# A change to a kernel

A Trainium2 kernel in raw Bass. Each change is traced through the code before it is run; then its result is given, and at the end why.

## The inputs

From the reference program:

~~~python
D_MODEL = 1024
BATCH = 1
SEQ = 256
DEPTH = 1
N_MIXERS = 4
RMS_EPS = 1e-6
N_MOD = 6
SB_HEADS = 16
SB_HEAD_DIM = D_MODEL // SB_HEADS
SB_QBLOCK = 128
GLA_HEADS = 4
GLA_DK = D_MODEL // (2 * GLA_HEADS)
GLA_DV = D_MODEL // GLA_HEADS
GLA_GATE_RANK = 16
GLA_GATE_TAU = 16.0
GLA_CHUNK = 64
GLA_IN = 2 * GLA_HEADS * GLA_DK + 2 * GLA_HEADS * GLA_DV + GLA_GATE_RANK
CONV_WIDTH = 3
DIL_PATTERNS = ((128, 1), (512, 4), (2048, 16))
DIL_GROUPS = len(DIL_PATTERNS)
DIL_HEADS = 8
DIL_HEAD_DIM = 64
DIL_QBLOCK = 128
MOE_GROUPS = 4
MOE_PER_GROUP = 8
MOE_EXPERTS = MOE_GROUPS * MOE_PER_GROUP
MOE_TOPK = 2
MOE_D_FF = D_MODEL // 2
MOE_BLOCK = 128
N_SB = (DEPTH + 3) // N_MIXERS
N_GLA = (DEPTH + 2) // N_MIXERS
N_CONV = (DEPTH + 1) // N_MIXERS
N_DIL = DEPTH // N_MIXERS
CHUNK = 64
M_HEADS = 4
M_HEAD_DIM = D_MODEL // M_HEADS
M_WIDTH = M_HEADS * M_HEAD_DIM
CONV_K = 4
SGU_BLOCK = 128
SGU_GROUPS = 4
SGU_WIDTH = D_MODEL
SGU_GROUP_DIM = SGU_WIDTH // SGU_GROUPS
def setup_inputs(seed=0):
    out = dict(first_inputs(seed))
    for name, value in second_inputs(seed + 1).items():
        if name != "x":
            out[name + "_2"] = value
    return out
def setup_inputs(seed=0):
    import zlib
    import numpy as np
    out = dict(_drawn_inputs(seed))
    spreads = {}
    factors = {'ada_b': 3.695,
     'norm_g': 4.145,
     'moe_b_grp': 8.0,
     'moe_b_exp': 8.0,
     'mlstm_conv_b_2': 8.0,
     'mlstm_b_igate_2': 200.0,
     'mlstm_head_norm_g_2': 4.508,
     'sgu_norm_g_2': 4.004,
     'sgu_norm_b_2': 30.099,
     'ffn2_norm_g_2': 3.111}
    for name, (base, spread) in spreads.items():
        noise = np.random.default_rng([zlib.crc32(name.encode()), seed]).standard_normal(out[name].shape)
        drawn = base * np.exp(spread * noise) if base else spread * noise
        out[name] = __import__('jax').numpy.asarray(drawn.astype(out[name].dtype))
    for name, factor in factors.items():
        out[name] = (out[name] * factor).astype(out[name].dtype)
    return out
~~~

## The kernel

This version passes the check below. Parts that the changes do not touch are left out, as marked.

~~~python
from contextlib import ExitStack
import concourse.bass as bass
from concourse import mybir
FP32 = mybir.dt.float32
INT32 = mybir.dt.int32
F32R = mybir.dt.float32r
ALU = mybir.AluOpType
ACT = mybir.ActivationFunctionType
AX = mybir.AxisListType.X
P = 128
D = 1024
T = 256
NT = T // P
KD = D // P
# ... lines 15 to 17 left out
HEADS, DH = 16, 64
BLK = 3 * P
GROUPS, EXPERTS, FF_E = 4, 32, 512
CAP = 32
EG = P // CAP
NEG = EXPERTS // EG
ROUNDS = T // CAP
KF_E = FF_E // P
FF = 2816
NF = FF // P
MH, MD = 4, 256
CONV_K = 4
SG, SGC = 4, 256
RING_A, RING_B = 6, 3
SLOT = 4096
UNITS_PER_GROUP = KD + KF_E
SPLITS = 3
HALF = SLOT // 2
PAIRS = HEADS // 2
SH1, SC1, G1, SH2, SC2, G2 = range(6)
# ... lines 38 to 41 left out
        self.uses, self.emptied, self.filled, self.turn = {}, [0] * 8, [0] * 8, 0
# ... lines 43 to 52 left out
        for tt in range(NT):
# ... lines 54 to 65 left out
        for tt in range(NT):
# ... lines 67 to 118 left out
        for tt in range(NT):
            plan.use(("mv", u, tt))
    for u in range(4):
        for tt in range(NT):
# ... lines 123 to 128 left out
        for tt in range(NT):
            plan.use(("mo", u, tt))
    for u in range(2):
        for tt in range(NT):
            plan.use(("mgm", u, tt))
    for tt in range(NT):
# ... lines 135 to 137 left out
        for tt in range(NT):
# ... lines 139 to 141 left out
        for tt in range(NT):
# ... lines 143 to 148 left out
        self.engine, self.sem, self.count = engine, sem, 0
# ... lines 150 to 153 left out
    def link(self, ins):
        self.engine.wait_ge(self.sem, self.step(ins))
    def wait(self, count):
        self.engine.wait_ge(self.sem, count)
def build_program(nc, x_in, c_in, ada_w, ada_b, norm_g, final_g, sb_w_in, sb_w_out, moe_w_grp, moe_b_grp,
# ... lines 159 to 163 left out
    with ctx:
# ... lines 165 to 181 left out
        def area(name, offset, *sizes, dt=FP32):
            return shaped(place(name, offset, [P, *sizes], dt)[0][:], sizes)
        def sem(name):
            return ctx.enter_context(nc.semaphore(name))
        BASE = -(-nc.sbuf_base // 64) * 64
        TAIL, TAIL_END, REST, REST_END = RING_B * SLOT, RING_A * SLOT, 32792, 53192
        at = [TAIL_END]
        x_at = at[0]
# ... lines 190 to 197 left out
        ones = sb("ones", [P, P])
# ... lines 199 to 201 left out
        iota = sb("iota", [P, EXPERTS])
        iotam = sb("iotam", [P, EXPERTS])
        ccol = sb("ccol", [P, 2, KD])
        ss = sb("ss", [P, 7, NT])
        eps = sb("eps", [P, 2])
        rs = sb("rs", [P, 7, NT])
        wr = sb("wr", [P, KD, GROUPS + EXPERTS])
        rbias = sb("rbias", [P, GROUPS + EXPERTS])
        gbias = sb("gbias", [P, 2 * MH])
        wif = sb("wif", [P, KD, 2 * MH])
        posm = sb("posm", [P, NT, EXPERTS])
# ... lines 213 to 219 left out
        rs_row = area("rs_row", REST + 2048, T)
        qkT = area("qkT", REST + 8192, 2 * KD, T)
        vtok = area("vtok", REST + 12288, NT, D)
# ... lines 223 to 229 stand in the diff
        ehTl = area("ehTl", x_at, KD, T, dt=F32R)
        xs = x.rearrange("p t d -> p (t d)").rearrange("p (k n) -> p k n", k=KD)
        oTh = area("oTh", REST, KD, T, dt=F32R)
# ... lines 233 to 237 left out
        spread = gain0[:, 640:896].rearrange("p (a n) -> p a n", a=2)
        adp = gain1.rearrange("p (a n) -> p a n", a=2)
        vec = area("vec", REST + 18944, 1456)
# ... lines 241 to 250 stand in the diff
        m_sel = area("m_sel", REST + 8192, NT, EG, CAP)
        m_wsel = area("m_wsel", REST + 8448, NT, EG, CAP)
        m_xT = area("m_xT", REST + 8704, KD, P)
        m_wT = area("m_wT", REST + 9728, NT, P)
        m_sg = area("m_sg", REST + 9984, FF_E)
        m_h = area("m_h", REST + 10496, FF_E)
        m_hT = area("m_hT", REST + 11008, KF_E, P)
        m_y = area("m_y", REST + 11520, D)
        route = area("route", REST + 14592, 704)
# ... lines 260 to 294 left out
        def slot_a(n):
            s = n % RING_A
            return ring[:, s * SLOT:(s + 1) * SLOT]
        def slot_b(n):
            s = n % RING_B
            return ring[:, s * SLOT:(s + 1) * SLOT]
# ... lines 301 to 306 stand in the diff
            "x_landed", "c_landed", "vectors_landed", "router_landed", "colrows_landed", "ws_landed", "if_landed",
            "gain_sg_landed", "out_stored"))
        gain_in = [sem(f"gain_landed{i}") for i in range(8)]
# ... lines 310 to 317 stand in the diff
        early_h, early_l, early_mid = sem("early_high"), sem("early_rest"), sem("early_half_used")
        hTh_s, split_h, split_l, mid_used = sem("hT_high"), sem("split_high"), sem("split_rest"), sem("half_used")
# ... lines 320 to 330 left out
        r_diff, r_exp, r_sel, r_done = sem("rt_diff"), sem("rt_exp"), sem("rt_selected"), sem("rt_done")
# ... lines 332 to 335 left out
        class Experts:
            def __init__(self, tag, credit):
                self.credit = credit
                self.used = sem(f"{tag}_used")
                self.sel, self.xa, self.xv, self.sg, self.h = (sem(f"{tag}_{n}") for n in (
# ... lines 341 to 346 left out
        main, over = Experts("moe", 0), Experts("over", RING_A)
        over_in = [sem(f"over{s}_in") for s in range(RING_A)]
        def await_unit_used(eng, unit):
            kind, u = unit[0], unit[1]
            if kind == "ada":
                eng.wait_ge(ada_used, 2 * ADA_ORDER.index(u) + unit[2] + 1)
            else:
                eng.wait_ge(early_l, 2 * (u + (6 if kind == "out" else 0) + 1))
# ... lines 355 to 358 left out
        def open_bank(pe, name):
            b, n, _ = uses[name]
            if n:
                pe.wait_ge(bank_free[b], n)
            return psum[:, b, :]
        def filled(ins, name):
            ins.then_inc(bank_full[uses[name][0]], 1)
        def await_full(eng, name, nth=1):
            b, _, f = uses[name]
            eng.wait_ge(bank_full[b], f + nth)
            return psum[:, b, :]
        def emptied(ins, name):
            ins.then_inc(bank_free[uses[name][0]], 1)
        def await_copied(eng, name):
            b, n, _ = uses[name]
# ... lines 374 to 379 left out
        def await_ada(eng, a):
            eng.wait_ge(ada_used, 2 * ADA_ORDER.index(a) + 2)
            return bank(("ada", a))
        units_a = [("ada", SC1, 0), ("ada", SC1, 1), ("qkv", 0), ("ada", SH1, 0), ("ada", SH1, 1)]
        units_a += [("qkv", j) for j in range(1, 6)]
# ... lines 385 to 390 stand in the diff
                     ("z", 0), ("z", 1), ("o", 0), ("o", 1), ("gm", 0), ("gm", 1), ("gs", 0), ("gs", 1)]
        n_in, n_out = FF // 256, -(-NF // 4)
# ... lines 393 to 395 left out
        at_b = {u: n for n, u in enumerate(units_b)}
# ... lines 397 to 423 left out
        def raw_half(h):
            n, i, _ = halves[h]
            unit, flat = units_b[n], slot_b(n)
# ... lines 427 to 430 left out
            return flat[:, i * HALF:(i + 1) * HALF]
        def split_half(h, part):
            unit, flat = units_b[halves[h][0]], part[h % SPLITS]
            if unit[0] == "in":
                return flat.rearrange("p (k w n) -> p k w n", k=KD, w=2)
            if unit[0] == "mix" and unit[1] in ("q", "k"):
                return flat.rearrange("p (k n) -> p k n", k=KD)
# ... lines 438 to 444 stand in the diff
            return h < 8 or h >= EARLY_QKV
        def early_raw(h):
            flat = slot_a(at_a[early_unit(h)])
            if by_feature(h):
                return flat.rearrange("p (k f n) -> p f k n", k=KD, f=2)[:, h % 2]
            return flat[:, (h % 2) * HALF:(h % 2 + 1) * HALF]
        def early_half(h, part):
            flat = part[early_buffer(h)]
            return by_k(flat) if by_feature(h) else flat
        def await_early_used(eng, h):
            if h < 8:
                await_full(eng, ("qk", h // 2, h % 2))
            elif h >= EARLY_QKV:
                await_full(eng, ("out", (h - EARLY_QKV) // 2, h % 2))
            elif h % 2 == 0:
                eng.wait_ge(early_mid, (h - 8) // 2 + 1)
            else:
                await_full(eng, ("v", h // 2 - 4, 1))
# ... lines 463 to 469 left out
        gate_v = moe_w_gate[0].rearrange("e (p k) n -> p e (k n)", k=KD)
        up_v = moe_w_up[0].rearrange("e (p k) n -> p e (k n)", k=KD)
        down_v = moe_w_down[0].rearrange("e (p k) n -> p e (k n)", k=KF_E)
        def by_k(flat, k=KD):
# ... lines 474 to 476 left out
        def _(sp):
            def load_k(slot, view, cols, landed):
                dst = by_k(slot)
# ... lines 480 to 484 left out
            def small_loads():
                with nc.allow_non_contiguous_dma(reason="36 router columns"):
                    sp.dma_start(wr[:, :, 0:GROUPS], moe_w_grp[0].rearrange("(k p) n -> p k n", p=P)).then_inc(rt_s, 16)
                    sp.dma_start(wr[:, :, GROUPS:], moe_w_exp[0].rearrange("(k p) n -> p k n", p=P)).then_inc(rt_s, 16)
                    sp.dma_start(wif, mixin_v[:, :, 4 * D:4 * D + 2 * MH]).then_inc(if_s, 16)
                sp.dma_start(rbias[:, 0:GROUPS], row(moe_b_grp[0])).then_inc(rt_s, 16)
                sp.dma_start(rbias[:, GROUPS:], row(moe_b_exp[0])).then_inc(rt_s, 16)
                sp.dma_start(gbias[:, 0:MH], row(b_igate[0])).then_inc(if_s, 16)
                sp.dma_start(gbias[:, MH:], row(b_fgate[0])).then_inc(if_s, 16)
                sp.dma_start(rows84[0:64, :], conv_w[0].rearrange("j (f p) -> (j f) p", p=P)).then_inc(colrow_s, 16)
                sp.dma_start(rows84[64:80, :], conv_b[0].rearrange("(f p) -> f p", p=P)).then_inc(colrow_s, 16)
                sp.dma_start(rows84[80:84, :], sgu_b_s[0]).then_inc(colrow_s, 16)
            for tt in range(NT):
                sp.dma_start(x[:, tt, :], x_in[0, P * tt:P * tt + P, :]).then_inc(x_in_s, 16)
            for n, unit in enumerate(units_a):
                if n == RING_A:
                    small_loads()
                if n >= RING_A:
                    await_unit_used(sp, units_a[n - RING_A])
                if unit[0] == "ada":
                    dst, (_, a, s) = by_k(slot_a(n), 4), unit
                    for i in range(2):
                        ks = slice(4 * s + 2 * i, 4 * s + 2 * i + 2)
                        sp.dma_start(dst[:, 2 * i:2 * i + 2, :], ada_v[:, ks, D * a:D * a + D])\
                          .then_inc(wa_in[n % RING_A], 16)
# ... lines 510 to 534 stand in the diff
            with sp.If(longest > CAP):
                sp.wait_ge(main.used, NEG * UNITS_PER_GROUP)
                with sp.Fori(0, ROUNDS - 1) as r:
                    with sp.If(longest > (r + 1) * CAP):
                        with sp.Fori(0, NEG) as g:
                            expert_units(0, g, r * NEG + g, over, over_in)
                    sp.end_ifs()
                sp.wait_ge(x_ready, NT)
            sp.end_ifs()
            done_a = NA + NEG * UNITS_PER_GROUP
            for n, unit in enumerate(units_b):
                if n < RING_B:
                    last = max(m for m in range(done_a) if m % RING_A == n)
                    sp.wait_ge(main.used, last - NA + 1)
                else:
                    sp.wait_ge(split_l, first_half[n - RING_B + 1])
                dst, s = slot_b(n), wb_in[n % RING_B]
                if unit[0] == "in":
                    view, j = ffin_v[unit[1]], unit[2]
                    dst = dst.rearrange("p (k w n) -> p k w n", k=KD, w=2)
                    for w in range(2):
                        lo = w * FF + 256 * j
                        sp.dma_start(dst[:, :, w, :], view[:, :, lo:lo + 256]).then_inc(s, 16)
                elif unit[0] == "down":
                    view, j = ffout_v[unit[1]], unit[2]
                    k = min(4, NF - 4 * j)
                    dst = dst.rearrange("p (k n) -> p k n", k=4)
# ... lines 562 to 569 left out
        def _(pool):
# ... lines 571 to 575 left out
            g.memset(ones, 1.0).then_inc(consts, 1)
# ... lines 577 to 579 left out
            g.affine_select(out=ident, in_=ident, compare_op=ALU.not_equal, fill=1.0, base=0,
                            pattern=[[-1, P]], channel_multiplier=1).then_inc(consts, 1)
            g.affine_select(out=neg_ge, in_=neg_ge, compare_op=ALU.is_ge, fill=0.0, base=0,
                            pattern=[[-1, P]], channel_multiplier=1).then_inc(consts, 1)
            g.affine_select(out=lt, in_=lt, compare_op=ALU.is_gt, fill=0.0, base=0,
                            pattern=[[1, P]], channel_multiplier=-1).then_inc(consts, 1)
            g.affine_select(out=le, in_=le, compare_op=ALU.is_ge, fill=0.0, base=0,
                            pattern=[[1, P]], channel_multiplier=-1).then_inc(consts, 1)
            g.affine_select(out=pick, in_=pick, compare_op=ALU.not_equal, fill=1.0, base=0,
                            pattern=[[-1, MH], [0, P]], channel_multiplier=1).then_inc(consts, 1)
# ... lines 590 to 596 stand in the diff
            def diag(t):
                return t.rearrange("p (b q) -> p b q", b=3)[:, 0::2, :]
            def keep_causal(m, done):
                g.affine_select(out=m, in_=m, compare_op=ALU.is_gt, fill=0.0, base=0,
                                pattern=[[0, 2], [1, P]], channel_multiplier=-1).then_inc(done, 1)
            for p in range(PAIRS + 1):
# ... lines 603 to 612 left out
            for h in range(MH):
                pool.wait_ge(d_s, h + 1)
                m = diag(decay[:, h, :])
                g.affine_select(out=m, in_=m, compare_op=ALU.is_ge, fill=0.0, base=0,
                                pattern=[[0, 2], [1, P]], channel_multiplier=-1).then_inc(dm_s, 1)
# ... lines 618 to 630 left out
        def _(act):
# ... lines 632 to 653 left out
            def root_of_variance(n, var):
                a.preload_act_table_set("sqrt_and_others")
                act.wait_ge(var_ready, n + 1)
                a.activation(var, var, ACT.Sqrt, bias=eps[:, 1:2]).then_inc(inv_ready, 1)
            def ada_part(n):
                a_ = ADA_ORDER[n]
                b = await_ada(act, a_)
                if n >= 2:
                    act.wait_ge(cols_s, n - 1)
                emptied(a.activation(adp[:, n % 2, :], b, ACT.Copy), ("ada", a_))
                await_copied(act, ("ada", a_))
# ... lines 665 to 673 left out
            emptied(a.activation(rs_row, b[:, 0:T], ACT.Sqrt, scale=1.0 / D, bias=eps[:, 0:1]), ("squares", 0))
            await_copied(act, ("squares", 0))
            act.sem_inc(root_s, 1)
# ... lines 677 to 690 stand in the diff
            early_high(0)
            early_high(1)
            ada_part(1)
            act.wait_ge(xs_s, 2)
            act.wait_ge(cols_s, 2)
            for c in range(KD):
                a.activation(ehTh[:, c, :], xs[:, c, :], ACT.Identity, bias=acol[:, SH1, c:c + 1]).then_inc(h_high, 1)
# ... lines 698 to 705 left out
            await_early_used(act, 11)
            a.preload_act_table_set("natural_log_exp_and_others")
            for p in range(PAIRS + 2):
                for h in (2 * p, 2 * p + 1):
                    if p < PAIRS:
                        s = att_az[:, h % 4, :]
                        b = await_full(act, ("z", h))
                        if h >= 4:
                            act.wait_ge(z_sp, h - 3)
# ... lines 715 to 724 stand in the diff
                        w = att_a[:, g % 4, :]
                        a.activation(w, w, ACT.Exp).then_inc(z_a, 1)
# ... lines 727 to 739 left out
            b = await_full(act, ("logits",))
            a.activation(rs2, b[:, 0:192].rearrange("p (t n) -> p t n", t=NT)[:, :, 64], ACT.Sqrt, scale=1.0 / D,
                         bias=eps[:, 0:1]).then_inc(root2_s, 1)
# ... lines 743 to 747 left out
            back(0)
            act.wait_ge(r_diff, 1)
# ... lines 750 to 756 stand in the diff
                for half in range(2):
                    b = bank(("T", 1, tt, half))
                    ins = a.activation(at_p[:, 64 * half:64 * half + 64, :], b.rearrange("t (p k) -> t p k", k=KD),
                                       ACT.Copy, scale=rs2[:, tt:tt + 1])
                    emptied(ins, ("T", 1, tt, half))
            def expert_copies(it, S):
                act.wait_ge(S.x_full, it + 1)
# ... lines 764 to 767 left out
                await_units(act, S, it, KD - 2)
                a.activation(m_sg, psum[:, 4, :], ACT.Silu).then_inc(S.sg, 1)
                act.wait_ge(S.hT_full, it + 1)
# ... lines 771 to 776 left out
            act.wait_ge(perm_s, 1)
# ... lines 778 to 790 left out
            def split_to(limit):
                while given[0] < min(limit, len(halves)):
# ... lines 793 to 800 left out
                    src, dst = raw_half(h), split_half(h, wh)
# ... lines 802 to 818 left out
            def ffn(n):
# ... lines 820 to 828 left out
                base = at_b["in", n, 0]
# ... lines 830 to 940 left out
        def _(dve):
# ... lines 942 to 973 left out
                emptied(v.tensor_copy(adp[:, n % 2, :], b), ("ada", a))
                await_copied(dve, ("ada", a))
                dve.sem_inc(part_s, 1)
            def ada_col(n):
                a = ADA_ORDER[n]
                b = await_full(dve, ("col", a))
                ins = v.tensor_tensor(acol[:, a, :], b[:, 0:KD], bias_col(a), ALU.add)
                emptied(ins, ("col", a))
                await_copied(dve, ("col", a))
                if a in (SC1, SC2):
                    dst, g = (g1n, vcol[:, 48:56]) if a == SC1 else (g2n, vcol[:, 56:64])
# ... lines 985 to 999 left out
            def early_rest(h):
                dve.wait_ge(early_h, h + 1)
                v.tensor_tensor(early_half(h, ewl), early_raw(h), early_half(h, ewh).bitcast(FP32), ALU.subtract)\
                 .then_inc(early_l, 1)
# ... lines 1004 to 1024 left out
            def softplus_head(h):
# ... lines 1026 to 1029 left out
                v.scalar_tensor_tensor(att_sp[:, h % 4, :], b[:, 0:BLK], 0.0, att_az[:, h % 4, :],
                                       ALU.max, ALU.add).then_inc(z_sp, 1)
            def router_columns():
                dve.wait_ge(rt_s, 64)
                v.tensor_tensor(wrp[:, :, 0:36], wr, g2n.unsqueeze(2).to_broadcast([P, KD, 36]), ALU.mult)\
                 .then_inc(wrp_s, 1)
                for i, col in enumerate((g2n, acol[:, SH2, :])):
# ... lines 1037 to 1044 stand in the diff
                dve.sem_inc(perm_s, 1)
            def weight_logs(g):
                b = await_full(dve, ("z", g), 2)
# ... lines 1048 to 1050 left out
            for p in range(PAIRS + 2):
                for i in range(2):
                    if 1 <= p <= PAIRS:
                        weight_logs(2 * p - 2 + i)
                    if p < PAIRS:
                        softplus_head(2 * p + i)
                if p in ADA_AT:
# ... lines 1058 to 1075 stand in the diff
                    for f in range(2):
                        c = 4 * u + 2 * i + f
                        ins = v.scalar_tensor_tensor(xT[:, c, :], b[:, T * f:T * f + T], acol[:, G1, c:c + 1], xT[:, c, :],
                                                     ALU.mult, ALU.add)
                        if f == 0:
                            ins.then_inc(x2_s, 1)
# ... lines 1082 to 1087 stand in the diff
            emptied(v.tensor_copy(lgT, b[0:96, 0:T]), ("router", 0))
            def rt(at, *shape):
                size = 1
                for n in shape:
                    size *= n
# ... lines 1093 to 1106 stand in the diff
            def wide8(s):
                return s.unsqueeze(3).to_broadcast([P, NT, GROUPS, EXPERTS // GROUPS])
            def by_group(s):
                return s.rearrange("p a (g e) -> p a g e", g=GROUPS)
            dve.wait_ge(root2_s, 1)
            v.reciprocal(rs2, rs2).then_inc(rs2_s, 1)
# ... lines 1113 to 1152 stand in the diff
            b = await_full(dve, ("router", 1))
            dve.wait_ge(r_sel, 1)
            link(v.tensor_reduce(cmax[0:1, :], b[0:1, 64:96], AX, ALU.max))
            v.tensor_copy(maxcount, cmax[0:1, :]).then_inc(r_done, 1)
            ins = v.scalar_tensor_tensor(posm, b[:, 0:64].rearrange("p (a n) -> p a n", a=NT), 1.0, chosen,
# ... lines 1158 to 1164 stand in the diff
                if S is over:
                    dve.wait_ge(S.steps, steps - 1)
                slots = iota[:, 0:CAP].unsqueeze(1).unsqueeze(1).to_broadcast([P, NT, EG, CAP])
                v.tensor_tensor(m_sel, slots, per_slot(posm), ALU.is_equal).then_inc(S.steps, 1)
                dve.wait_ge(S.steps, steps)
                v.tensor_tensor(m_wsel, m_sel, per_slot(gw), ALU.mult).then_inc(S.sel, 1)
                dve.wait_ge(S.x_full, it + 1)
# ... lines 1172 to 1175 left out
                dve.wait_ge(S.sg, it + 1)
                await_units(dve, S, it, KD)
                v.tensor_tensor(m_h.rearrange("p (c q) -> p q c", c=KF_E), m_sg.rearrange("p (q c) -> p q c", c=KF_E),
                                psum[:, 5, :].rearrange("p (q c) -> p q c", c=KF_E), ALU.mult).then_inc(S.h, 1)
                await_units(dve, S, it, UNITS_PER_GROUP)
                for half in range(2):
                    sl = slice(NB * half, NB * half + NB)
                    v.tensor_tensor(m_y[:, sl], psum[:, 6 + half, :], g2b[:, sl], ALU.mult).then_inc(S.y, 1)
                dve.wait_ge(S.c_full, it + 1)
# ... lines 1185 to 1229 left out
            def ffn(n):
# ... lines 1231 to 1242 left out
                base = at_b["in", n, 0]
# ... lines 1244 to 1277 left out
            def gates_in():
# ... lines 1279 to 1282 left out
                ins = v.tensor_tensor(gates, b[:, 0:16].rearrange("p (a n) -> p a n", a=NT),
# ... lines 1284 to 1459 left out
        def _(pe):
# ... lines 1461 to 1496 left out
            def split_feature_unit(names, take, src, ready=None):
                for name in names:
                    _, uh, ul, _ = take()
# ... lines 1500 to 1521 left out
            def ada(a, s):
                n = at_a["ada", a, s]
                pe.wait_ge(wa_in[n % RING_A], 32 * (n // RING_A + 1))
                w = by_k(slot_a(n), 4)
                b = open_bank(pe, ("ada", a)) if s == 0 else bank(("ada", a))
                for i in range(4):
                    for h in range(2):
                        e = 2 * h + i % 2
                        last = t.matmul(b[CAP * e:CAP * e + CAP, :], crep[:, 4 * s + i, :], w[:, i, NB * h:NB * h + NB],
                                        start=(s == 0 and i < 2), stop=(s == 1 and i >= 2))
                last.then_inc(ada_used, 1)
# ... lines 1533 to 1575 left out
            for p in range(PAIRS + 2):
# ... lines 1577 to 1596 left out
                if p >= 2:
# ... lines 1598 to 1604 left out
                    for g in (2 * n, 2 * n + 1):
                        po = DH * (g % 2)
                        last = t.matmul(b[po:po + DH, P:T], vtok[:, 1, DH * g:DH * g + DH], att_a[:, g % 4, T:BLK],
                                        start=False, stop=True)
# ... lines 1609 to 1632 stand in the diff
            def route_product(c):
                if c == 0:
                    pe.wait_ge(wrp_s, 1)
                    open_bank(pe, ("router", 0))
# ... lines 1637 to 1639 left out
                last = t.matmul(router[64:96, 0:T], ones[:, 0:CAP], sq2[:, c % 2, :], start=(c == 0), stop=(c == KD - 1))
                last.then_inc(ss2_s, 1)
                return last
# ... lines 1643 to 1648 stand in the diff
            b = open_bank(pe, ("logits",))
            await_copied(pe, ("router", 0))
            t.transpose(b[:, 0:96], lgT[:, 0:P], ident[0:96, 0:96])
            filled(t.transpose(b[:, 96:192], lgT[:, P:T], ident[0:96, 0:96]), ("logits",))
# ... lines 1653 to 1667 left out
            chosen = route[:, 560:560 + NT * EXPERTS].rearrange("p (a n) -> p a n", a=NT)
            b = open_bank(pe, ("router", 1))
            pe.wait_ge(r_sel, 1)
            t.matmul(b[:, 0:32], lt, chosen[:, 0, :], start=True, stop=True)
            t.matmul(b[:, 32:64], ones, chosen[:, 0, :], start=True, stop=False)
            t.matmul(b[:, 32:64], lt, chosen[:, 1, :], start=False, stop=True)
            t.matmul(b[:, 64:96], ones, chosen[:, 0, :], start=True, stop=False)
            last = t.matmul(b[:, 64:96], ones, chosen[:, 1, :], start=False, stop=True)
# ... lines 1676 to 1688 stand in the diff
                last.then_inc(S.x_full, 1)
                pe.wait_ge(S.xa, it + 1)
# ... lines 1691 to 1699 stand in the diff
                    for kk in range(4):
                        k = 4 * (u // 4) + kk
                        for e in range(EG):
                            last = t.matmul(psum[CAP * e:CAP * e + CAP, 4 + i, :], m_xT[:, k, CAP * e:CAP * e + CAP],
                                            w[e // 2][:, e % 2, kk, :], start=(k == 0), stop=(k == KD - 1))
                            if kk == 3 and e % 2 == 1:
                                last.then_inc(S.used, 1)
                pe.wait_ge(S.h, it + 1)
# ... lines 1708 to 1710 left out
                pe.wait_ge(S.hT, it + 1)
                for u in range(0, KF_E, 2):
                    w = two_slots(KD + u, 2)
                    for kk in range(2):
                        f = u + kk
                        for half in range(2):
                            for e in range(EG):
# ... lines 1718 to 1721 left out
                                if kk == 1 and half == 1 and e % 2 == 1:
                                    last.then_inc(S.used, 1)
                for half in range(2):
                    pe.wait_ge(S.y, 2 * it + (half + 1))
                    for tt in range(NT):
# ... lines 1727 to 1734 stand in the diff
                pe.sem_inc(over.used, RING_A)
# ... lines 1736 to 1742 stand in the diff
            transposes(2)
            pe.wait_ge(colrow_s, 48)
            b = open_bank(pe, ("cols",))
            filled(t.transpose(b[:, 0:84], rows84, ident[0:84, 0:84]), ("cols",))
            def ffn(n):
                for j in range(n_in):
                    banks = [open_bank(pe, (kind, n, j)) for kind in ("gate", "up")]
                    for f in range(2):
                        h, uh, ul, _ = next_half()
# ... lines 1752 to 1874 left out
def kernel(**inputs):
# ... lines 1876 to 1880 left out
    for name in _INS:
        a = np.ascontiguousarray(inputs[name])
        arrays[f"in_{name}_dram"] = a
        args.append(nc.dram_tensor(f"in_{name}_dram", a.shape, FP32, kind="ExternalInput").ap())
    args.append(nc.dram_tensor("out_0_dram", (1, T, D), FP32, kind="ExternalOutput").ap())
# ... lines 1886 to 1888 left out
~~~

## The check

Each version is built for the chip and then run in the instruction-level simulator with its race detector on. The run must end, and the outputs must be finite and agree with the reference within bounds. A version can fail by a data race, a semaphore race, a deadlock, NaN or inf, wrong values, a read of memory that it has not written, or a refusal by the build. The simulator fills memory that was never written with NaN and refuses most reads of bytes that still belong to an earlier tile. The race detector takes semaphore waits and drains, with what follows from them, as order. Queue order serves between TensorE's matmuls and transposes, except in the row-tile case below; on another engine it does not order a compute instruction's write after an earlier compute instruction's read, whatever the distance. It also counts as data races, when nothing orders them, two engines on one PSUM bank and 32-partition quadrant, reads included; two matmuls from different row tiles of one tiling mode into one bank and quadrant; and two Pool instructions in which different Q7 cores both read or both write the same 16 partitions, the cores being counted from each operand's start partition. A wait on an engine's compute instruction covers its earlier compute instructions. Most reads of SBUF or PSUM bytes last written under another tensor's name are refused, padding included.

## Change 1, to the kernel above

~~~diff
--- before.py
+++ after.py
@@ -223,7 +223,7 @@
         att_az = area("att_az", REST + 14336, 4, BLK)
         att_sp = area("att_sp", REST + 15872, 4, BLK)
         att_a = area("att_a", REST + 17408, 4, BLK)
-        early_at = [(REST + 14336, REST + 14336 + HALF), (REST + 4096, REST + 4096 + HALF), (REST + 10240, REST + 2048)]
+        early_at = [(REST + 14336, REST + 14336 + HALF), (REST + 4096, REST + 4096 + HALF), (x_at, REST + 2048)]
         ewh = [area(f"ewh{i}", early_at[i][0], HALF, dt=F32R) for i in range(3)]
         ewl = [area(f"ewl{i}", early_at[i][1], HALF, dt=F32R) for i in range(3)]
         ehTh = area("ehTh", REST, KD, T, dt=F32R)
@@ -241,10 +241,11 @@
         vcol, acol = vec[:, 0:64], vec[:, 64:112].rearrange("p (a n) -> p a n", a=6)
         g1n, g2n = vec[:, 112:120], vec[:, 120:128]
         wrp = vec[:, 128:640].rearrange("p (k n) -> p k n", k=KD)
-        rbias2, pm16, em8 = vec[:, 640:676], vec[:, 680:696], vec[:, 696:704]
-        expert_cols = vec[:, 704:720].rearrange("p (a n) -> p a n", a=2)
+        pm16, em8 = vec[:, 680:696], vec[:, 696:704]
         lgT = vec[0:96, 720:976]
-        rs2 = vec[:, 976:978]
+        shift_w = vec[:, 980:1268].rearrange("p (k n) -> p k n", k=KD)
+        shift_p = vec[:, 1268:1304]
+        expert_cols, rs2 = ccol, rs[:, 0, :]
         def bias_col(a):
             return vcol[:, KD * a:KD * a + KD]
         g2b = area("g2b", REST + 12544, D)
@@ -301,6 +302,7 @@
         bank_full = [sem(f"bank{b}_full") for b in range(8)]
         bank_free = [sem(f"bank{b}_free") for b in range(8)]
         wa_in = [sem(f"wa{s}_in") for s in range(RING_A)]
+        spare_in = [sem(f"spare{s}_in") for s in range(3)]
         wb_in = [sem(f"wb{s}_in") for s in range(RING_B)]
         consts = sem("consts")
         x_in_s, c_in_s, vec_in_s, rt_s, colrow_s, ws_s, if_s, gsg_s, out_s = (sem(n) for n in (
@@ -310,8 +312,8 @@
         part_s, ada_used, cols_s = sem("ada_copied"), sem("ada_unit_used"), sem("ada_columns")
         sq_s, root_s, xs_s, h_high, h_rest = (sem(n) for n in (
             "x_squared", "x_root", "x_scaled", "h_high", "h_rest"))
-        masks_s, wrp_s, spread_s, perm_s = (sem(n) for n in (
-            "masks", "router_scaled", "columns_spread", "expert_columns"))
+        bias_s, wrp_s, spread_s, perm_s = (sem(n) for n in (
+            "shift_summed", "router_scaled", "columns_spread", "expert_columns"))
         x2_s, sq2_s, ss2_s, root2_s, rs2_s = (sem(n) for n in (
             "x2_ready", "x2_squared", "x2_summed", "x2_root", "x2_rs"))
         oh_s = sem("att_o_high")
@@ -385,6 +387,17 @@
         units_a += [("ada", a, s) for a in (G1, SC2, SH2, G2) for s in range(2)] + [("out", j) for j in range(2)]
         at_a = {u: n for n, u in enumerate(units_a)}
         NA = len(units_a)
+        FIRST_ORDER = (0, 1, 2, 6, 3, 4, 5, 7, 8, 9, 10, 11)
+        spare = [area(f"spare{i}", REST + at, SLOT) for i, at in enumerate((4096, 0, 16304))]
+        def first_place(u):
+            if 6 <= u < 9:
+                return spare[u - 6], spare_in[u - 6], 32
+            n = NA + u if u < RING_A else NA + RING_A + {9: 0, 10: 2, 11: 3}[u]
+            return slot_a(n), wa_in[n % RING_A], 32 * (n // RING_A + 1)
+        def later_place(first, u, it, S, landed):
+            n = first + u
+            fewer = 32 if S is main and n % RING_A in ((NA + 1) % RING_A, (NA + 4) % RING_A, (NA + 5) % RING_A) else 0
+            return slot_a(n), landed[n % RING_A], it * 64 + (32 * (n // RING_A + 1) - fewer)
         mix_cols = {"q": 0, "k": D, "v": 2 * D, "o": 3 * D, "z": 4 * D + 2 * MH,
                     "gm": 6 * D + 2 * MH, "gs": 7 * D + 2 * MH}
         mix_units = [("q", 0), ("q", 1), ("k", 0), ("k", 1), ("v", 0), ("v", 1), ("z", 2), ("z", 3),
@@ -438,7 +451,7 @@
             return flat
         EARLY_QKV, EARLY = 12, 16
         def early_buffer(h):
-            return h % 2 if h < EARLY_QKV else (1, 2, 0, 1)[h - EARLY_QKV]
+            return h % 2 if h < EARLY_QKV else (1, 2, 0, 2)[h - EARLY_QKV]
         def early_unit(h):
             return ("qkv", h // 2) if h < EARLY_QKV else ("out", (h - EARLY_QKV) // 2)
         def by_feature(h):
@@ -510,25 +523,37 @@
                 else:
                     view = {"qkv": sbin_v, "out": sbout_v}[unit[0]]
                     load_k(slot_a(n), view, unit[1] * NB, wa_in[n % RING_A])
+            def expert_unit(u, g, dst, landed):
+                dst = dst.rearrange("p (e n) -> p e n", e=2)
+                if u < KD:
+                    view, lo = (gate_v, up_v)[u // 2 % 2], 4 * FF_E * (u // 4)
+                else:
+                    view, lo = down_v, 2 * D * ((u - KD) // 2)
+                for a in range(2):
+                    sp.dma_start(dst[:, a:a + 1, :],
+                                 view[:, bass.ds(g * EG + 2 * (u % 2) + a, 1), lo:lo + 2 * D]).then_inc(landed, 16)
             def expert_units(first, g, it, S, landed):
                 for u in range(UNITS_PER_GROUP):
                     n = first + u
-                    if S is main and isinstance(it, int) and u < RING_A:
-                        await_unit_used(sp, units_a[NA - RING_A + u])
-                    else:
-                        sp.wait_ge(S.used, it * UNITS_PER_GROUP + (u + 1 - RING_A + S.credit))
-                    dst = slot_a(n)
-                    s = landed[n % RING_A]
-                    dst = dst.rearrange("p (e n) -> p e n", e=2)
-                    if u < KD:
-                        view, lo = (gate_v, up_v)[u // 2 % 2], 4 * FF_E * (u // 4)
-                    else:
-                        view, lo = down_v, 2 * D * ((u - KD) // 2)
-                    for a in range(2):
-                        sp.dma_start(dst[:, a:a + 1, :],
-                                     view[:, bass.ds(g * EG + 2 * (u % 2) + a, 1), lo:lo + 2 * D]).then_inc(s, 16)
-            expert_units(NA, 0, 0, main, wa_in)
-            with sp.Fori(1, NEG) as g:
+                    sp.wait_ge(S.used, it * UNITS_PER_GROUP + (u + 1 - RING_A + S.credit))
+                    expert_unit(u, g, slot_a(n), landed[n % RING_A])
+            for u in FIRST_ORDER:
+                dst, landed, _ = first_place(u)
+                if u < RING_A:
+                    await_unit_used(sp, units_a[NA - RING_A + u])
+                elif u == 6:
+                    await_full(sp, ("out", 0, 0))
+                elif u == 7:
+                    await_full(sp, ("out", 1, 1))
+                elif u == 8:
+                    await_full(sp, ("logits",))
+                else:
+                    sp.wait_ge(main.used, {9: 1, 10: 3, 11: 4}[u])
+                expert_unit(u, 0, dst, landed)
+            for u in (1, 0, 2, 3, 4, 5, 6, 7, 8, 9, 10, 11):
+                sp.wait_ge(main.used, {1: 2, 0: 10, 2: 11, 3: 12, 4: 5, 5: 6}.get(u, UNITS_PER_GROUP + u + 1 - RING_A))
+                expert_unit(u, 1, slot_a(NA + u), wa_in[(NA + u) % RING_A])
+            with sp.Fori(2, NEG) as g:
                 expert_units(NA, g, g, main, wa_in)
             sp.wait_ge(r_done, 1)
             longest = sp.value_load(maxcount, min_val=0, max_val=T)
@@ -590,7 +615,7 @@
             for e in range(EG):
                 chain.link(g.affine_select(out=strip[:, e // 2, :], in_=strip[:, e // 2, :], compare_op=ALU.not_equal,
                                            fill=1.0, base=-CAP * e, pattern=[[0, P]], channel_multiplier=1))
-            g.iota(iota, pattern=[[1, EXPERTS]], base=0, channel_multiplier=0,
+            g.iota(iota, pattern=[[1, EXPERTS]], base=1, channel_multiplier=0,
                    allow_small_or_imprecise_dtypes=True).then_inc(consts, 1)
             g.iota(iotam, pattern=[[1, EXPERTS]], base=-64, channel_multiplier=0,
                    allow_small_or_imprecise_dtypes=True).then_inc(consts, 1)
@@ -677,14 +702,12 @@
             def early_high(h):
                 n = at_a[early_unit(h)]
                 act.wait_ge(wa_in[n % RING_A], 32 * (n // RING_A + 1))
-                if h == EARLY_QKV:
+                if h == EARLY_QKV or h == EARLY_QKV + 1:
                     await_early_used(act, EARLY_QKV - 1)
-                elif h == EARLY_QKV + 1:
-                    await_full(act, ("z", HEADS - 1))
                 elif h == EARLY_QKV + 2:
                     act.wait_ge(z_o, HEADS)
                 elif h == EARLY_QKV + 3:
-                    await_early_used(act, EARLY_QKV)
+                    await_early_used(act, EARLY_QKV + 1)
                 elif h >= 2:
                     await_early_used(act, h - 2)
                 a.activation(early_half(h, ewh), early_raw(h), ACT.Copy).then_inc(early_h, 1)
@@ -715,10 +738,8 @@
                         chain.link(a.activation(s, b[:, 0:BLK], ACT.Abs))
                         chain.link(a.activation(s, s, ACT.Exp, scale=-1.0))
                         a.activation(s, s, ACT.Ln, bias=1.0).then_inc(z_log, 1)
-                if p == PAIRS - 2:
-                    early_high(12)
-                if p == PAIRS:
-                    early_high(13)
+                if p in (4, 5):
+                    early_high(EARLY_QKV + p - 4)
                 for g in (2 * p - 2, 2 * p - 1):
                     if 1 <= p <= PAIRS:
                         await_copied(act, ("z", g))
@@ -750,7 +771,7 @@
             a.activation(route[:, 0:8], route[:, 0:8], ACT.Exp).then_inc(r_exp, 1)
             back(1)
             act.wait_ge(r_diff, 2)
-            a.activation(route[:, 64:128], route[:, 64:128], ACT.Exp).then_inc(r_exp, 1)
+            a.activation(route[:, 64:66], route[:, 64:66], ACT.Exp).then_inc(r_exp, 1)
             act.wait_ge(rs2_s, 1)
             for tt in range(NT):
                 at_p = hn[:, tt, :].rearrange("t (k p) -> t p k", k=KD)
@@ -1037,8 +1058,11 @@
                     v.tensor_tensor(spread[:, i, :].rearrange("p (k r) -> p k r", k=KD),
                                     col.unsqueeze(2).to_broadcast([P, KD, 16]),
                                     pm16.unsqueeze(1).to_broadcast([P, KD, 16]), ALU.mult).then_inc(spread_s, 1)
+                link(v.tensor_tensor(shift_w, wr, acol[:, SH2, :].unsqueeze(2).to_broadcast([P, KD, 36]), ALU.mult))
+                v.tensor_reduce(shift_p, shift_w.rearrange("p k n -> p n k"), AX, ALU.add).then_inc(bias_s, 1)
+            def router_bias():
                 b = await_full(dve, ("bias",))
-                emptied(v.tensor_tensor(rbias2, b[:, 0:36], rbias, ALU.add), ("bias",))
+                emptied(v.tensor_tensor(rbias, b[:, 0:36], rbias, ALU.add), ("bias",))
                 b = await_full(dve, ("perm",))
                 emptied(v.tensor_copy(expert_cols, b[:, 0:16].rearrange("p (a n) -> p a n", a=2)), ("perm",))
                 await_copied(dve, ("perm",))
@@ -1058,18 +1082,15 @@
                     ada_part(ADA_ORDER.index(ADA_AT[p]))
                 if p - 1 in ADA_AT:
                     ada_col(ADA_ORDER.index(ADA_AT[p - 1]))
-                if p == PAIRS - 2:
-                    early_rest(12)
-                if p == PAIRS - 1:
-                    router_columns()
-                if p == PAIRS:
-                    early_rest(13)
+                if p in (4, 5):
+                    early_rest(EARLY_QKV + p - 4)
                 if p >= 2:
                     n = p - 2
                     b = bank(("o", n))
                     dve.wait_ge(oh_s, n + 1)
                     emptied(v.tensor_tensor(oTl[:, n, :], b[:, 0:T], oTh[:, n, :].bitcast(FP32), ALU.subtract), ("o", n))
             early_rest(14)
+            router_columns()
             for u in range(2):
                 for i in range(2):
                     b = await_full(dve, ("out", u, i))
@@ -1082,6 +1103,8 @@
                         else:
                             emptied(ins, ("out", u, i))
                     if u == 0 and i == 0:
+                        router_bias()
+                    if u == 0 and i == 1:
                         early_rest(15)
             dve.wait_ge(ss2_s, KD)
             b = bank(("router", 0))
@@ -1093,14 +1116,13 @@
                 flat = route[:, at:at + size]
                 return flat if len(shape) == 1 else flat.rearrange("p (a b) -> p a b", a=shape[0])
             gl_e = rt(0, NT, GROUPS)
-            ex = rt(64, NT, EXPERTS)
+            e2 = rt(64, NT)
             logit = rt(128, NT, 36)
             gl, el = logit[:, :, 0:GROUPS], logit[:, :, GROUPS:]
-            ohg, t4, negm = rt(208, NT, GROUPS), rt(216, NT, GROUPS), rt(224, NT, GROUPS)
-            one_of = rt(240, NT, EXPERTS)
-            pm, t32 = rt(304, NT, EXPERTS), rt(368, NT, EXPERTS)
+            t4 = rt(216, NT, GROUPS)
+            masked, pm, t32 = (rt(at, NT, EXPERTS) for at in (240, 304, 368))
             oh1, oh2, chosen = rt(432, NT, EXPERTS), rt(496, NT, EXPERTS), rt(560, NT, EXPERTS)
-            gmax, gsum, emax, esum, idx, p1, p2, den = (rt(640 + 4 * n, NT) for n in range(8))
+            gmax, gsum, top1, top2, idx, p1, p2, den = (rt(640 + 4 * n, NT) for n in range(8))
             cmax = rt(700, 1)
             def wide(s, n):
                 return s.unsqueeze(2).to_broadcast([P, NT, n])
@@ -1113,40 +1135,33 @@
             dve.wait_ge(rs2_s, 1)
             b = bank(("logits",))
             for tt in range(NT):
-                ins = v.scalar_tensor_tensor(logit[:, tt, :], b[:, 96 * tt:96 * tt + 36], rs2[:, tt:tt + 1], rbias2,
+                ins = v.scalar_tensor_tensor(logit[:, tt, :], b[:, 96 * tt:96 * tt + 36], rs2[:, tt:tt + 1], rbias,
                                              ALU.mult, ALU.add)
             emptied(ins, ("logits",))
             await_copied(dve, ("logits",))
-            def first_max(dst, src, top, n, tmp):
-                link(v.tensor_reduce(top, src, AX, ALU.max))
+            def first_max(dst, src, top, n, tmp, op=ALU.is_equal):
+                index = iotam[:, 0:n].unsqueeze(1).to_broadcast([P, NT, n])
                 link(v.tensor_tensor(tmp, src, wide(top, n), ALU.is_equal))
-                link(v.tensor_tensor(tmp, tmp, iotam[:, 0:n].unsqueeze(1).to_broadcast([P, NT, n]), ALU.mult))
+                link(v.tensor_tensor(tmp, tmp, index, ALU.mult))
                 link(v.tensor_reduce(idx, tmp, AX, ALU.min))
-                link(v.tensor_tensor(dst, iotam[:, 0:n].unsqueeze(1).to_broadcast([P, NT, n]), wide(idx, n), ALU.is_equal))
+                link(v.tensor_tensor(dst, index, wide(idx, n), op))
             dve.wait_ge(consts, 11)
-            first_max(ohg, gl, gmax, GROUPS, t4)
+            link(v.tensor_reduce(gmax, gl, AX, ALU.max))
             v.tensor_tensor(gl_e, gl, wide(gmax, GROUPS), ALU.subtract).then_inc(r_diff, 1)
-            link(v.tensor_scalar(t4, ohg, -1.0, None, ALU.add))
-            link(v.tensor_scalar(negm, t4, 1e30, None, ALU.mult))
-            link(v.tensor_tensor(by_group(t32), by_group(el), wide8(negm), ALU.add))
-            link(v.tensor_reduce(emax, t32, AX, ALU.max))
-            v.tensor_tensor(ex, t32, wide(emax, EXPERTS), ALU.subtract).then_inc(r_diff, 1)
-            dve.wait_ge(r_exp, 1)
+            first_max(t4, gl, gmax, GROUPS, t4, ALU.not_equal)
+            link(v.scalar_tensor_tensor(by_group(masked), wide8(t4), -1e30, by_group(el), ALU.mult, ALU.add))
+            link(v.tensor_reduce(top1, masked, AX, ALU.max))
+            first_max(oh1, masked, top1, EXPERTS, t32)
+            link(v.scalar_tensor_tensor(pm, oh1, -2e30, masked, ALU.mult, ALU.add))
+            link(v.tensor_reduce(top2, pm, AX, ALU.max))
+            v.tensor_tensor(e2, top2, top1, ALU.subtract).then_inc(r_diff, 1)
+            first_max(oh2, pm, top2, EXPERTS, t32)
+            v.tensor_tensor(chosen, oh1, oh2, ALU.add).then_inc(r_sel, 1)
+            dve.wait_ge(r_exp, 2)
             link(v.tensor_reduce(gsum, gl_e, AX, ALU.add))
-            dve.wait_ge(r_exp, 2)
-            link(v.tensor_reduce(esum, ex, AX, ALU.add))
-            link(v.reciprocal(esum, esum))
-            link(v.tensor_tensor(one_of, ex, wide(esum, EXPERTS), ALU.mult))
-            link(v.tensor_tensor(by_group(pm), by_group(one_of), wide8(t4), ALU.add))
-            first_max(oh1, pm, p1, EXPERTS, t32)
-            link(v.scalar_tensor_tensor(pm, oh1, -4.0, pm, ALU.mult, ALU.add))
-            first_max(oh2, pm, p2, EXPERTS, t32)
-            v.tensor_tensor(chosen, oh1, oh2, ALU.add).then_inc(r_sel, 1)
-            link(v.tensor_tensor(den, p1, p2, ALU.add))
-            link(v.tensor_tensor(den, den, gsum, ALU.mult))
-            link(v.reciprocal(den, den))
-            link(v.tensor_tensor(p1, p1, den, ALU.mult))
-            link(v.tensor_tensor(p2, p2, den, ALU.mult))
+            link(v.scalar_tensor_tensor(den, e2, 1.0, gsum, ALU.add, ALU.mult))
+            link(v.reciprocal(p1, den))
+            link(v.tensor_tensor(p2, e2, p1, ALU.mult))
             link(v.tensor_tensor(gw, oh1, wide(p1, EXPERTS), ALU.mult))
             link(v.tensor_tensor(t32, oh2, wide(p2, EXPERTS), ALU.mult))
             link(v.tensor_tensor(gw, gw, t32, ALU.add))
@@ -1158,7 +1173,6 @@
                                          ALU.add, ALU.mult)
             emptied(ins, ("router", 1))
             await_copied(dve, ("router", 1))
-            link(v.tensor_scalar(posm, posm, -1.0, None, ALU.add))
             def expert_steps(g, it, S, steps):
                 def per_slot(t):
                     return t[:, :, bass.ds(g * EG, EG)].unsqueeze(3).to_broadcast([P, NT, EG, CAP])
@@ -1609,24 +1623,10 @@
                         last.then_inc(z_o, 1)
                 if p < 6:
                     ada(ADA_ORDER[2 + p // 2], p % 2)
-                if p == PAIRS:
-                    ada(G2, 0)
-                    ada(G2, 1)
+                if p >= PAIRS - 1 and p <= PAIRS:
+                    ada(G2, p - PAIRS + 1)
                 if p - 1 in ADA_AT:
                     ada_col(ADA_ORDER.index(ADA_AT[p - 1]))
-                if p == PAIRS - 1:
-                    pe.wait_ge(rt_s, 64)
-                    pe.wait_ge(cols_s, 5)
-                    b = open_bank(pe, ("bias",))
-                    for k in range(KD):
-                        last = t.matmul(b[:, 0:36], acol[:, SH2, k:k + 1].to_broadcast([P, P]), wr[:, k, :],
-                                        start=(k == 0), stop=(k == KD - 1))
-                    filled(last, ("bias",))
-                    b = open_bank(pe, ("perm",))
-                    pe.wait_ge(spread_s, 2)
-                    for i in range(2):
-                        last = t.matmul(b[:, KD * i:KD * i + KD], spread[:, i, :], em8, start=True, stop=True)
-                    filled(last, ("perm",))
             for p in range(KD):
                 await_copied(pe, ("o", p))
             router = bank(("router", 0))
@@ -1643,6 +1643,15 @@
             for n in range(5):
                 if n < 4:
                     split_feature_unit([("out", n // 2, n % 2)], next_early, (oTh, oTl))
+                if n == 0:
+                    pe.wait_ge(bias_s, 1)
+                    b = open_bank(pe, ("bias",))
+                    filled(t.matmul(b[:, 0:36], ones, shift_p, start=True, stop=True), ("bias",))
+                    pe.wait_ge(spread_s, 2)
+                    b = open_bank(pe, ("perm",))
+                    for i in range(2):
+                        last = t.matmul(b[:, KD * i:KD * i + KD], spread[:, i, :], em8, start=True, stop=True)
+                    filled(last, ("perm",))
                 if n:
                     route_product(2 * n - 2)
                     last = route_product(2 * n - 1)
@@ -1676,13 +1685,14 @@
             filled(last, ("router", 1))
             for name in [("T", 1, tt, i) for tt in range(NT) for i in range(2)] + [("logits",), ("router", 1)]:
                 await_copied(pe, name)
-            def expert_group(it, S, first, landed):
+            def expert_group(it, S, first, landed, steps):
                 pe.wait_ge(S.acc, it + 1)
-                pe.wait_ge(S.sel, it + 1)
+                pe.wait_ge(S.steps, steps)
                 for c in range(KD):
                     for tt in range(NT):
                         t.matmul(psum[:, c // 4, P * (c % 4):P * (c % 4) + P], hn[:, tt, P * c:P * c + P],
                                  m_sel[:, tt].rearrange("p e s -> p (e s)"), start=(tt == 0), stop=(tt == NT - 1))
+                pe.wait_ge(S.sel, it + 1)
                 for tt in range(NT):
                     last = t.transpose(psum[:, 3, P * tt:P * tt + P],
                                        m_wsel[:, tt].rearrange("p e s -> p (e s)"), ident)
@@ -1691,9 +1701,13 @@
                 pe.wait_ge(S.xv, it + 1)
                 def two_slots(u, rows):
                     both = []
-                    for n in (first + u, first + u + 1):
-                        pe.wait_ge(landed[n % RING_A], it * 64 + 32 * (n // RING_A + 1))
-                        both.append(slot_a(n).rearrange("p (e k n) -> p e k n", e=2, k=rows))
+                    for v in (u, u + 1):
+                        if S is main and isinstance(it, int):
+                            flat, s, count = first_place(v)
+                        else:
+                            flat, s, count = later_place(first, v, it, S, landed)
+                        pe.wait_ge(s, count)
+                        both.append(flat.rearrange("p (e k n) -> p e k n", e=2, k=rows))
                     return both
                 for u in range(0, KD, 2):
                     w, i = two_slots(u, 4), u // 2 % 2
@@ -1727,8 +1741,9 @@
                         last = t.matmul(psum[:, 2 * tt + half, :], m_wT[:, tt, :], m_y[:, NB * half:NB * half + NB],
                                         start=True, stop=True)
                 last.then_inc(S.c_full, 1)
-            with pe.Fori(0, NEG) as g:
-                expert_group(g, main, NA, wa_in)
+            expert_group(0, main, NA, wa_in, 1)
+            with pe.Fori(1, NEG) as g:
+                expert_group(g, main, NA, wa_in, g + 1)
             pe.wait_ge(r_done, 1)
             longest = pe.value_load(maxcount, min_val=0, max_val=T)
             with pe.If(longest > CAP):
@@ -1736,7 +1751,7 @@
                 with pe.Fori(0, ROUNDS - 1) as r:
                     with pe.If(longest > (r + 1) * CAP):
                         with pe.Fori(0, NEG) as g:
-                            expert_group(r * NEG + g, over, 0, over_in)
+                            expert_group(r * NEG + g, over, 0, over_in, r * (NEG + 1) + g + 2)
                     pe.end_ifs()
             pe.end_ifs()
             pe.wait_ge(main.acc, NEG + 1)
~~~

### Trace

1. The hunks in order.
 - `early_at[2]` high part moves from REST+10240 to `x_at`.
 - `rbias2` goes. `expert_cols` becomes `ccol`, and `rs2` becomes `rs[:, 0, :]`. `shift_w` (vec 980:1268) and `shift_p` (1268:1304) appear.
 - `spare_in` and `bias_s` are added, and `masks_s` goes.
 - `FIRST_ORDER`, three spare areas, `first_place` and `later_place` are added.
 - `early_buffer` becomes (1, 2, 0, 2).
 - SP issues groups 0 and 1 by hand, and the loop starts at 2.
 - `iota` base becomes 1, and the posm decrement goes.
 - ACT and DVE run early halves 12 and 13 at p = 4, 5. Half 15 waits for half 13. ACT's second Exp covers two columns.
 - DVE sums the shift itself. `router_columns` and `router_bias` move, and top-2 selection is rewritten.
 - PE splits `ada(G2, …)` over p = 7, 8, and moves bias and perm after out(0,0). `expert_group` waits `S.steps` and then `S.sel`, and group 0 leaves the loop.

2. Slots. `units_a` has 5+5+8+2 = 20 units, so NA = 20. First-group u = 0..5 are n = 20..25, in slots 2,3,4,5,0,1. Units 9, 10, 11 are n = 26, 28, 29, in slots 2, 4, 5. Does each overwrite wait long enough? `main.used` rises once per unit in order. Slot 2 held u=0 (wait 1), slot 4 held u=2 (wait 3), slot 5 held u=3 (wait 4). Each wait is exact.

3. Group 1. Slot 3 held u=1 (wait 2). Slot 2 held u=9 (wait 10). Slots 4 and 5 held u=10 and 11 (waits 11, 12). Slots 0 and 1 held u=4 and 5 (waits 5, 6). At u=6 the wait is 12+6+1-6 = 13, the completion of group 1's unit 0. From group 2 on, u=0 waits 24+0+1-6 = 19, which covers group 1's u=6 in slot 2. All hold.

4. Landed counts. Slot 3 had n = 3, 9, 15, so 96. Group 0 adds one unit (128) and group 1's u=1 makes 160. `later_place` gives 64+32·4-32 = 160. Slot 0 had four units (128), then 160, then 192; the formula gives 64+32·5-32 = 192. Slot 2 had 96, then 160 after two group-0 units, then 192; the formula gives 64+128 = 192. Each spare semaphore gets 32 once and is waited at 32. Can two units fill one count together? The next load of a slot waits for `used`, which follows PE's landed wait, so partial increments never mix.

5. SP liveness. Unit 6 waits for out(0,0) ahead of u=3. Nothing before out(0,0) needs u ≥ 3. The out units are n = 18, 19 and wait only for units 12, 13, the two SC2 units, which PE uses at p = 2, 3. So half 12 at p=4 and half 13 at p=5 can land. No cycle shows here.

6. Early buffers. Half 12 takes buffer 1 and half 13 buffer 2. ACT awaits half 11's use, ("v", 1, 1) full, so `ehTl` at `x_at` is dead. Half 14 uses buffer 0 after `z_o`. Half 15 reuses buffer 2 after out(0,1) full, which is half 13's reader. DVE reaches `early_rest(15)` after u=0, i=1, and PE needs it only at n=3. Does `oTl` live at `x_at`? Its line is left out. It cannot be at REST+2048, since the old half 13 wrote `ewl[2]` there while `oTl` was live. It might follow the q rows of `qkT` or lie elsewhere; the printed lines do not decide it.

7. Spare areas. Spare 0 (REST+4096..8192) covers buffer 1, whose last reader is out(0,0), since half 15 left it. Spare 1 (REST..4096) covers `oTh` and `ewl[2]`, last read by out(1,1), the event awaited. Spare 2 (REST+16304..20400) covers part of buffer 0, the attention tiles and `vec`. The logits wait covers `lgT` and `wrp`. `rs2`, `expert_cols` and the summed bias are what DVE and the experts still need, and all three have left `vec`. `route` ends at REST+15296, below it. Any later reader of `acol` for G2 is in unprinted lines.

8. Moved bias and perm. PE issues out(0,0), then waits `bias_s`. DVE produced it in `router_columns`, before waiting on out(0,0). DVE then runs `router_bias`, while PE goes on to out(0,1), which needs only half 13. So no cycle there. Could bank order break, with `uses` left as it was and bias now opened after `ada(G2, 0)` and out(0,0)? That depends on the left-out plan lines. A bank shared with a use that is planned after bias but now opened before it would hang; nothing printed shows one.

9. Removed PE waits. `rt_s` and `cols_s` went with the block. `shift_p` is made on DVE after its own `rt_s` wait of 64, and `bias_s` orders PE. `ones` times `shift_p` sums over partitions, the same bias as before. The in-place `rbias` write precedes perm's copy, and `await_copied(dve, ("perm",))` covers it before the logit read.

10. Router arithmetic. `t4` is 1 outside the chosen group, so `masked` is el or about -1e30. oh1 is the first maximum and `pm` lowers it by 2e30. e2 = exp(top2-top1); p1 = 1/((1+e2)·gsum) and p2 = e2·p1, the old normalized weights. The `r_exp` wait of 2 covers both Exp calls. `chosen` is read by DVE after `r_sel`. Each in-place step is linked.

11. The new `scalar_tensor_tensor` has three free dims. Is it legal? `t4` folds to 8×(step 0)8, `el` to 2×32 and the output to 64, so each pattern is at most 2-D once merged. The operands are SBUF fp32. The Trainium skill does not say what this instruction's layout allows.

12. posm is now position+1 for chosen tokens and 0 for the others; `iota` runs 1..32, so 0 never matches. Later rounds only lower it. `await_copied(dve, ("router", 1))` orders it without the removed link.

13. `S.steps`. For the overflow, round r begins with one increment, then one per group: r·9+1+(g+1) = r·(NEG+1)+g+2, PE's argument. Main gives g+1. `m_wsel` is still read only after `S.sel`, and `hn` is covered by the T-bank waits.

14. Weighing. Every printed count and order closes. Open are the home of `oTl`, the bank plan and the instruction's dims. The riskiest new access is PE's read of group 0 from spare 2 over `vec`, closed by `await_full(sp, ("logits",))` with `rs2`, `expert_cols` and the bias moved out. The forecast is a pass, with a deadlock over banks as the main alternative.

Verdict before the run: it passes the check (chance of passing: 66 in 100).

### Result

The version passed the check. It also gave the right result on a Trainium2 chip.

## Why change 1 passed

A near version failed with a semaphore race:

~~~text
SemaphoreRace: PE (I-4158) waits for semaphore $119 wa3_in >= 128, which can be met by SP (I-207) (incremented it to 112), SP (I-208) (incremented it to 128) and also by SP (I-213) (incremented it to 144), SP (I-214) (incremented it to 160): on hardware the wait may pass after either.
~~~

From that version to this one:

~~~diff
--- before.py
+++ after.py
@@ -303,4 +303,5 @@
         bank_free = [sem(f"bank{b}_free") for b in range(8)]
         wa_in = [sem(f"wa{s}_in") for s in range(RING_A)]
+        spare_in = [sem(f"spare{s}_in") for s in range(3)]
         wb_in = [sem(f"wb{s}_in") for s in range(RING_B)]
         consts = sem("consts")
@@ -390,8 +391,12 @@
         spare = [area(f"spare{i}", REST + at, SLOT) for i, at in enumerate((4096, 0, 16304))]
         def first_place(u):
-            if u < RING_A:
-                return NA + u, slot_a(NA + u)
-            n = NA + RING_A + {6: 1, 7: 4, 8: 5, 9: 0, 10: 2, 11: 3}[u]
-            return n, spare[u - 6] if u < 9 else slot_a(n)
+            if 6 <= u < 9:
+                return spare[u - 6], spare_in[u - 6], 32
+            n = NA + u if u < RING_A else NA + RING_A + {9: 0, 10: 2, 11: 3}[u]
+            return slot_a(n), wa_in[n % RING_A], 32 * (n // RING_A + 1)
+        def later_place(first, u, it, S, landed):
+            n = first + u
+            fewer = 32 if S is main and n % RING_A in ((NA + 1) % RING_A, (NA + 4) % RING_A, (NA + 5) % RING_A) else 0
+            return slot_a(n), landed[n % RING_A], it * 64 + (32 * (n // RING_A + 1) - fewer)
         mix_cols = {"q": 0, "k": D, "v": 2 * D, "o": 3 * D, "z": 4 * D + 2 * MH,
                     "gm": 6 * D + 2 * MH, "gs": 7 * D + 2 * MH}
@@ -534,5 +539,5 @@
                     expert_unit(u, g, slot_a(n), landed[n % RING_A])
             for u in FIRST_ORDER:
-                n, dst = first_place(u)
+                dst, landed, _ = first_place(u)
                 if u < RING_A:
                     await_unit_used(sp, units_a[NA - RING_A + u])
@@ -545,5 +550,5 @@
                 else:
                     sp.wait_ge(main.used, {9: 1, 10: 3, 11: 4}[u])
-                expert_unit(u, 0, dst, wa_in[n % RING_A])
+                expert_unit(u, 0, dst, landed)
             for u in (1, 0, 2, 3, 4, 5, 6, 7, 8, 9, 10, 11):
                 sp.wait_ge(main.used, {1: 2, 0: 10, 2: 11, 3: 12, 4: 5, 5: 6}.get(u, UNITS_PER_GROUP + u + 1 - RING_A))
@@ -1698,6 +1703,9 @@
                     both = []
                     for v in (u, u + 1):
-                        n, flat = first_place(v) if S is main and isinstance(it, int) else (first + v, slot_a(first + v))
-                        pe.wait_ge(landed[n % RING_A], it * 64 + 32 * (n // RING_A + 1))
+                        if S is main and isinstance(it, int):
+                            flat, s, count = first_place(v)
+                        else:
+                            flat, s, count = later_place(first, v, it, S, landed)
+                        pe.wait_ge(s, count)
                         both.append(flat.rearrange("p (e k n) -> p e k n", e=2, k=rows))
                     return both
~~~

The risky point is the load of first-group unit 6. `FIRST_ORDER` issues it soon after unit 1, and its only own wait is `await_full(sp, ("out", 0, 0))`, which shows neither that PE has passed unit 1's landed wait nor that unit 1's load has landed.

In the near version `first_place` gave unit 6 the number 27, so its two DMAs raised `wa_in[3]`, the semaphore of unit 1 (n = 21). Slot 3 had held n = 3, 9, 15, hence 96. Unit 1 takes the count to 112 and 128, unit 6 to 144 and 160. The message names these four values against PE's wait for 128; I-213 and I-214 are unit 6's, since no other load of group 0 raises `wa_in[3]` after unit 1 and group 1's first load waits for `main.used` 2.

The rule is in the message and in the Trainium skill's DMA page: two loads that are waited for separately must not be in flight on one semaphore, since early engine completions of one can fill the other's count.

Here `return spare[u - 6], spare_in[u - 6], 32` gives units 6, 7 and 8 a semaphore each, raised once to 32. `later_place` subtracts the missing 32 on slots 3, 0 and 1: group 1's unit 1 waits for 64 + 128 - 32 = 160, which is 128 plus its own 32. Its load waits for `main.used` 2, so it cannot fill unit 1's count.

The trace in hindsight. The forecast was right. Step 4 decided it: it recounted 128, 160 and 192 and asked whether two units can fill one count. One clause of it is false: "The next load of a slot waits for `used`, which follows PE's landed wait". Units 4 and 5 of group 0 wait for `early_l` at 14 and 16, which follow ACT's landed wait in `early_high`; the order still holds.

The pass shows no failure from the home of `oTl` (step 6), the bank plan (step 8) or the instruction's dims (step 11), all left open; the chip gave the right result too. Steps 12 ("Later rounds only lower it") and 13 ("round r begins with one increment") rested on left-out lines.

To carry over. When a prefetch is sent to spare buffers ahead of the ring's own reuse wait, check that it does not raise a ring slot's DMA semaphore while an earlier load's wait on it is still open, unless it is ordered after the increments which that wait counts, and recount every later wait on the slots that lose an increment.
